# Split early loading of two late weight slots, with the norm's throwaway squares moved over spent constants

A Trainium2 kernel in raw Bass, reviewed for correctness before it was run.

## The reference

~~~python
import math
import jax, jax.numpy as jnp
from jax import lax
import numpy as np
D_MODEL = 1024
BATCH = 1
SEQ = 256
DEPTH = 2
HEAD_DIM = 64
SWA_HEADS = 6
SWA_KV_HEADS = 2
SWA_WINDOW = 128
SWA_BLOCK = 128
SSD_HEADS = 6
SSD_HEAD_DIM = 64
SSD_D_INNER = SSD_HEADS * SSD_HEAD_DIM
SSD_GROUPS = 2
SSD_STATE = 64
SSD_CONV = 5
SSD_CHUNK = 128
DIFF_HEADS = 4
DIFF_QK_DIM = 32
DIFF_V_DIM = 2 * DIFF_QK_DIM
DIFF_Q_BLOCK = 128
N_ALIBI_HEADS = SWA_HEADS + DIFF_HEADS
A_Q_DIM = SWA_HEADS * HEAD_DIM
A_KV_DIM = SWA_KV_HEADS * HEAD_DIM
SSD_BC_DIM = SSD_GROUPS * SSD_STATE
SSD_CONV_DIM = SSD_D_INNER + 2 * SSD_BC_DIM
SSD_DT_DIM = 2 * SSD_HEADS
DIFF_QK_WIDTH = DIFF_HEADS * 2 * DIFF_QK_DIM
DIFF_V_WIDTH = DIFF_HEADS * DIFF_V_DIM
D_IN = A_Q_DIM + 2 * A_KV_DIM + SSD_D_INNER + SSD_CONV_DIM + SSD_DT_DIM + 2 * DIFF_QK_WIDTH + DIFF_V_WIDTH
D_MIX = A_Q_DIM + SSD_D_INNER + DIFF_V_WIDTH
N_EXPERT_GROUPS = 4
EXPERTS_PER_GROUP = 8
N_EXPERTS = N_EXPERT_GROUPS * EXPERTS_PER_GROUP
EXPERT_TOP_K = 2
D_FF_EXPERT = 512
NORM_EPS = 1e-6
kernel_name = 'hymba_style_hybrid_encoder_hmoe'
def rms_norm(x, w):
    xf = x.astype(jnp.float32)
    y = xf * lax.rsqrt(jnp.mean(xf * xf, axis=-1, keepdims=True) + NORM_EPS)
    return (y * w.astype(jnp.float32)).astype(x.dtype)
def alibi_slopes():
    return jnp.exp2(-8.0 * jnp.arange(1, N_ALIBI_HEADS + 1, dtype=jnp.float32) / N_ALIBI_HEADS)
def windowed_gqa_sink(q, k, v, sink, slopes):
    b, s = q.shape[0], q.shape[1]
    nb = s // SWA_BLOCK
    rep = SWA_HEADS // SWA_KV_HEADS
    f32 = jnp.float32
    qb = q.reshape(b, nb, SWA_BLOCK, SWA_KV_HEADS, rep, HEAD_DIM)
    pad = ((0, 0), (SWA_BLOCK, SWA_BLOCK), (0, 0), (0, 0))
    kp = jnp.pad(k, pad).reshape(b, nb + 2, SWA_BLOCK, SWA_KV_HEADS, HEAD_DIM)
    vp = jnp.pad(v, pad).reshape(b, nb + 2, SWA_BLOCK, SWA_KV_HEADS, HEAD_DIM)
    def band(t):
        return jnp.concatenate([t[:, :-2], t[:, 1:-1], t[:, 2:]], axis=2)
    kb, vb = band(kp), band(vp)
    scores = jnp.einsum('bnqgrd,bnkgd->bngrqk', qb, kb).astype(f32) * (HEAD_DIM ** -0.5)
    qi = jnp.arange(SWA_BLOCK)[:, None]
    kj = jnp.arange(3 * SWA_BLOCK)[None, :]
    rel = qi - kj + SWA_BLOCK
    kpos = jnp.arange(nb)[:, None] * SWA_BLOCK - SWA_BLOCK + jnp.arange(3 * SWA_BLOCK)[None, :]
    valid = (jnp.abs(rel) <= SWA_WINDOW)[None] & ((kpos >= 0) & (kpos < s))[:, None, :]
    bias = -slopes.astype(f32).reshape(SWA_KV_HEADS, rep)[:, :, None, None] * jnp.abs(rel).astype(f32)
    scores = jnp.where(valid[None, :, None, None], scores + bias[None, None], -jnp.inf)
    sink_l = sink.astype(f32).reshape(1, 1, SWA_KV_HEADS, rep, 1, 1)
    m = jnp.maximum(jnp.max(scores, axis=-1, keepdims=True), sink_l)
    p = jnp.exp(scores - m)
    denom = jnp.sum(p, axis=-1, keepdims=True) + jnp.exp(sink_l - m)
    probs = (p / denom).astype(v.dtype)
    out = jnp.einsum('bngrqk,bnkgd->bnqgrd', probs, vb)
    return out.reshape(b, s, SWA_HEADS * HEAD_DIM)
def diff_attention(q, k, v, lam_params, subln_w, slopes, lambda_init):
    b, s = q.shape[0], q.shape[1]
    nb = s // DIFF_Q_BLOCK
    f32 = jnp.float32
    lp = lam_params.astype(f32)
    lam = jnp.exp(jnp.sum(lp[0] * lp[1])) - jnp.exp(jnp.sum(lp[2] * lp[3])) + lambda_init
    qb = jnp.moveaxis(q.reshape(b, nb, DIFF_Q_BLOCK, DIFF_HEADS, 2, DIFF_QK_DIM), 1, 0)
    kpos = jnp.arange(s)
    sl = slopes.astype(f32)[None, :, None, None, None]
    def block(args):
        n, qn = args
        sc = jnp.einsum('bqhmd,bkhmd->bhmqk', qn, k).astype(f32) * (DIFF_QK_DIM ** -0.5)
        qpos = n * DIFF_Q_BLOCK + jnp.arange(DIFF_Q_BLOCK)
        dist = jnp.abs(qpos[:, None] - kpos[None, :]).astype(f32)
        a = jax.nn.softmax(sc - sl * dist, axis=-1)
        attn = (a[:, :, 0] - lam * a[:, :, 1]).astype(v.dtype)
        return jnp.einsum('bhqk,bkhd->bqhd', attn, v)
    out = lax.map(block, (jnp.arange(nb), qb))
    out = jnp.moveaxis(out, 0, 1).reshape(b, s, DIFF_HEADS, DIFF_V_DIM)
    out = rms_norm(out, subln_w) * (1.0 - lambda_init)
    return out.reshape(b, s, DIFF_HEADS * DIFF_V_DIM)
def ssd_chunked(x, dt, a, bm, cm):
    b, s, h, p = x.shape
    nc = s // SSD_CHUNK
    rep = h // SSD_GROUPS
    f32 = jnp.float32
    xdt = (x.astype(f32) * dt[..., None]).reshape(b, nc, SSD_CHUNK, h, p)
    da = jnp.cumsum((dt * a).reshape(b, nc, SSD_CHUNK, h), axis=2)
    bh = jnp.repeat(bm.astype(f32), rep, axis=2).reshape(b, nc, SSD_CHUNK, h, SSD_STATE)
    ch = jnp.repeat(cm.astype(f32), rep, axis=2).reshape(b, nc, SSD_CHUNK, h, SSD_STATE)
    lower = jnp.tril(jnp.ones((SSD_CHUNK, SSD_CHUNK), dtype=bool))[None, None, :, :, None]
    seg = da[:, :, :, None, :] - da[:, :, None, :, :]
    decay = jnp.exp(jnp.where(lower, seg, -jnp.inf))
    y_diag = jnp.einsum('bclsh,bcshp->bclhp', jnp.einsum('bclhn,bcshn->bclsh', ch, bh) * decay, xdt)
    to_end = jnp.exp(da[:, :, -1:, :] - da)
    states = jnp.einsum('bclhn,bclhp->bchpn', bh * to_end[..., None], xdt)
    chunk_decay = jnp.exp(da[:, :, -1, :])
    def step(carry, inp):
        st, dec = inp
        return carry * dec[:, :, None, None] + st, carry
    init = jnp.zeros((b, h, p, SSD_STATE), f32)
    _, prev = lax.scan(step, init, (jnp.moveaxis(states, 1, 0), jnp.moveaxis(chunk_decay, 1, 0)))
    prev = jnp.moveaxis(prev, 0, 1)
    y_off = jnp.einsum('bclhn,bchpn->bclhp', ch * jnp.exp(da)[..., None], prev)
    return (y_diag + y_off).reshape(b, s, h, p).astype(x.dtype)
def ssd_mixer(z, xbc, dt_raw, conv_w, conv_b, dt_bias, a_log, d_skip, norm_w):
    b, s = z.shape[0], z.shape[1]
    f32 = jnp.float32
    half = SSD_CONV // 2
    xbc = lax.conv_general_dilated(xbc, conv_w[:, None, :], window_strides=(1,), padding=[(half, half)],
                                   dimension_numbers=('NWC', 'WIO', 'NWC'), feature_group_count=SSD_CONV_DIM)
    xbc = jax.nn.silu(xbc + conv_b)
    xs, bm, cm = jnp.split(xbc, [SSD_D_INNER, SSD_D_INNER + SSD_BC_DIM], axis=-1)
    xs = xs.reshape(b, s, SSD_HEADS, SSD_HEAD_DIM)
    bm = bm.reshape(b, s, SSD_GROUPS, SSD_STATE)
    cm = cm.reshape(b, s, SSD_GROUPS, SSD_STATE)
    dt = jax.nn.softplus(dt_raw.astype(f32).reshape(b, s, 2, SSD_HEADS) + dt_bias.astype(f32))
    a = -jnp.exp(a_log.astype(f32))
    y_fwd = ssd_chunked(xs, dt[:, :, 0], a[0], bm, cm)
    def flip(t):
        return jnp.flip(t, axis=1)
    y_bwd = flip(ssd_chunked(flip(xs), flip(dt[:, :, 1]), a[1], flip(bm), flip(cm)))
    y = y_fwd + y_bwd + d_skip[:, None] * xs
    y = y.reshape(b, s, SSD_D_INNER) * jax.nn.silu(z)
    return rms_norm(y, norm_w)
def hierarchical_moe(h, w_rg, b_rg, w_re, b_re, w_gate, w_up, w_down):
    b, s, d = h.shape
    f32 = jnp.float32
    t = h.reshape(b * s, d)
    g_logits = (t @ w_rg + b_rg).astype(f32)
    g_sel = jnp.argmax(g_logits, axis=-1)
    g_gate = jnp.take_along_axis(jax.nn.softmax(g_logits, axis=-1), g_sel[:, None], axis=-1)
    e_logits = (t @ w_re + b_re).astype(f32).reshape(-1, N_EXPERT_GROUPS, EXPERTS_PER_GROUP)
    e_in = jnp.take_along_axis(e_logits, g_sel[:, None, None], axis=1)[:, 0]
    top_p, top_i = lax.top_k(jax.nn.softmax(e_in, axis=-1), EXPERT_TOP_K)
    combine = g_gate * top_p / jnp.sum(top_p, axis=-1, keepdims=True)
    expert_id = g_sel[:, None] * EXPERTS_PER_GROUP + top_i
    weights = jnp.sum(jax.nn.one_hot(expert_id, N_EXPERTS, dtype=f32) * combine[..., None], axis=1)
    weights = weights.astype(t.dtype)
    out = jnp.zeros_like(t)
    for gi in range(N_EXPERT_GROUPS):
        sl = slice(gi * EXPERTS_PER_GROUP, (gi + 1) * EXPERTS_PER_GROUP)
        hg = jnp.einsum('td,edf->tef', t, w_gate[sl])
        hu = jnp.einsum('td,edf->tef', t, w_up[sl])
        act = jax.nn.silu(hg) * hu * weights[:, sl, None]
        out = out + jnp.einsum('tef,efd->td', act, w_down[sl])
    return out.reshape(b, s, d)
def setup_inputs(seed: int = 0) -> dict:
    key = jax.random.key(seed)
    ks = jax.random.split(key, 24)
    f32 = jnp.float32
    def nrm(k, shape, scale):
        return jax.random.normal(k, shape, f32) * scale
    def gain(k, shape):
        return 1.0 + 0.02 * jax.random.normal(k, shape, f32)
    dt0 = jnp.exp(jax.random.uniform(ks[7], (DEPTH, 2, SSD_HEADS), f32, math.log(1e-3), math.log(1e-1)))
    return {
        'x': nrm(ks[0], (BATCH, SEQ, D_MODEL), 1.0),
        'attn_norm_w': gain(ks[1], (DEPTH, D_MODEL)),
        'w_in': nrm(ks[2], (DEPTH, D_MODEL, D_IN), D_MODEL ** -0.5),
        'swa_sink': nrm(ks[3], (DEPTH, SWA_HEADS), 0.5),
        'ssd_conv_w': nrm(ks[4], (DEPTH, SSD_CONV, SSD_CONV_DIM), SSD_CONV ** -0.5),
        'ssd_conv_b': nrm(ks[5], (DEPTH, SSD_CONV_DIM), 0.02),
        'ssd_dt_bias': dt0 + jnp.log(-jnp.expm1(-dt0)),
        'ssd_a_log': jnp.log(jax.random.uniform(ks[8], (DEPTH, 2, SSD_HEADS), f32, 1.0, 16.0)),
        'ssd_d': gain(ks[9], (DEPTH, SSD_HEADS)),
        'ssd_norm_w': gain(ks[10], (DEPTH, SSD_D_INNER)),
        'diff_lambda': nrm(ks[11], (DEPTH, 4, DIFF_QK_DIM), 0.1),
        'diff_subln_w': gain(ks[12], (DEPTH, DIFF_V_DIM)),
        'w_out': nrm(ks[13], (DEPTH, D_MIX, D_MODEL), D_MIX ** -0.5),
        'ffn_norm_w': gain(ks[14], (DEPTH, D_MODEL)),
        'w_router_group': nrm(ks[15], (DEPTH, D_MODEL, N_EXPERT_GROUPS), D_MODEL ** -0.5),
        'b_router_group': nrm(ks[16], (DEPTH, N_EXPERT_GROUPS), 0.01),
        'w_router_expert': nrm(ks[17], (DEPTH, D_MODEL, N_EXPERTS), D_MODEL ** -0.5),
        'b_router_expert': nrm(ks[18], (DEPTH, N_EXPERTS), 0.01),
        'w_gate': nrm(ks[19], (DEPTH, N_EXPERTS, D_MODEL, D_FF_EXPERT), D_MODEL ** -0.5),
        'w_up': nrm(ks[20], (DEPTH, N_EXPERTS, D_MODEL, D_FF_EXPERT), D_MODEL ** -0.5),
        'w_down': nrm(ks[21], (DEPTH, N_EXPERTS, D_FF_EXPERT, D_MODEL), D_FF_EXPERT ** -0.5),
        'final_norm_w': gain(ks[22], (D_MODEL,)),
    }
def reference(x, attn_norm_w, w_in, swa_sink, ssd_conv_w, ssd_conv_b, ssd_dt_bias, ssd_a_log, ssd_d,
              ssd_norm_w, diff_lambda, diff_subln_w, w_out, ffn_norm_w, w_router_group, b_router_group,
              w_router_expert, b_router_expert, w_gate, w_up, w_down, final_norm_w):
    b, s = x.shape[0], x.shape[1]
    slopes = alibi_slopes()
    swa_slopes, diff_slopes = slopes[:SWA_HEADS], slopes[SWA_HEADS:]
    sizes = [A_Q_DIM, A_KV_DIM, A_KV_DIM, SSD_D_INNER, SSD_CONV_DIM, SSD_DT_DIM,
             DIFF_QK_WIDTH, DIFF_QK_WIDTH, DIFF_V_WIDTH]
    offsets = [int(o) for o in np.cumsum(sizes)[:-1]]
    for l in range(DEPTH):
        h = rms_norm(x, attn_norm_w[l])
        proj = h @ w_in[l]
        a_q, a_k, a_v, b_z, b_xbc, b_dt, c_q, c_k, c_v = jnp.split(proj, offsets, axis=-1)
        y_a = windowed_gqa_sink(a_q.reshape(b, s, SWA_HEADS, HEAD_DIM),
                                a_k.reshape(b, s, SWA_KV_HEADS, HEAD_DIM),
                                a_v.reshape(b, s, SWA_KV_HEADS, HEAD_DIM), swa_sink[l], swa_slopes)
        y_b = ssd_mixer(b_z, b_xbc, b_dt, ssd_conv_w[l], ssd_conv_b[l], ssd_dt_bias[l], ssd_a_log[l],
                        ssd_d[l], ssd_norm_w[l])
        lambda_init = 0.8 - 0.6 * math.exp(-0.3 * l)
        y_c = diff_attention(c_q.reshape(b, s, DIFF_HEADS, 2, DIFF_QK_DIM),
                             c_k.reshape(b, s, DIFF_HEADS, 2, DIFF_QK_DIM),
                             c_v.reshape(b, s, DIFF_HEADS, DIFF_V_DIM),
                             diff_lambda[l], diff_subln_w[l], diff_slopes, lambda_init)
        x = x + jnp.concatenate([y_a, y_b, y_c], axis=-1) @ w_out[l]
        h = rms_norm(x, ffn_norm_w[l])
        x = x + hierarchical_moe(h, w_router_group[l], b_router_group[l], w_router_expert[l],
                                 b_router_expert[l], w_gate[l], w_up[l], w_down[l])
    return rms_norm(x, final_norm_w)
_drawn_inputs = setup_inputs
def setup_inputs(seed=0):
    import zlib
    import numpy as np
    out = dict(_drawn_inputs(seed))
    spreads = {}
    factors = {'swa_sink': 4.771,
     'diff_subln_w': 9.645,
     'b_router_group': 8.607,
     'b_router_expert': 9.336,
     'final_norm_w': 22.726,
     'ssd_d': 3.683,
     'ssd_norm_w': 2.834,
     'ffn_norm_w': 3.366}
    for name, (base, spread) in spreads.items():
        noise = np.random.default_rng([zlib.crc32(name.encode()), seed]).standard_normal(out[name].shape)
        drawn = base * np.exp(spread * noise) if base else spread * noise
        out[name] = __import__('jax').numpy.asarray(drawn.astype(out[name].dtype))
    for name, factor in factors.items():
        out[name] = (out[name] * factor).astype(out[name].dtype)
    return out
~~~

## The kernel before

This version passed the check below.

Parts that the change does not touch are left out, as marked.

~~~python
import math
from contextlib import ExitStack
import concourse.bass as bass
from concourse import mybir
ALU = mybir.AluOpType
ACT = mybir.ActivationFunctionType
AX_X = mybir.AxisListType.X
F32 = mybir.dt.float32
BF16 = mybir.dt.bfloat16
I32 = mybir.dt.int32
P = 128
DEPTH, SEQ, D = 2, 256, 1024
TT = SEQ // P
KC = D // P
EPS = 1e-6
NEG = -1e30
A_H, A_KV, A_D = 6, 2, 64
REP = A_H // A_KV
WINDOW = 128
S_H, S_P, S_N, S_G, TAPS = 6, 64, 64, 2, 5
S_IN = S_H * S_P
S_REP = S_H // S_G
C_H, C_QK, C_V = 4, 32, 64
A_Q, A_K = A_H * A_D, A_KV * A_D
S_CONV = S_IN + 2 * S_G * S_N
CC = S_CONV // P
O_AQ = 0
O_AK = O_AQ + A_Q
O_AV = O_AK + A_K
O_Z = O_AV + A_K
O_XBC = O_Z + S_IN
O_DT = O_XBC + S_CONV
O_CQ = O_DT + 2 * S_H
O_CK = O_CQ + 2 * C_H * C_QK
O_CV = O_CK + 2 * C_H * C_QK
D_IN = O_CV + C_H * C_V
D_MIX = A_Q + S_IN + C_H * C_V
MC = D_MIX // P
SLOPE = [2.0 ** (-8.0 * (i + 1) / (A_H + C_H)) for i in range(A_H + C_H)]
A_SCALE, C_SCALE = A_D ** -0.5, C_QK ** -0.5
W_IN_PIECES = [[(O_XBC, 512)], [(O_XBC + 512, O_CQ - O_XBC - 512), (O_CV, D_IN - O_CV)], [(O_AQ, O_AV)], [(O_AV, O_XBC - O_AV)],
               [(O_CQ, O_CV - O_CQ)]]
IN_WIDTH = [sum(w for _, w in piece) for piece in W_IN_PIECES]
DC = 2 * S_H + C_H * C_V
W_OUT_PIECES = [(0, 512), (512, 512)]
OUT_ROWS = MC // 2
PIECES = len(W_IN_PIECES) + len(W_OUT_PIECES)
PW = 512
NG, EPG = 4, 8
NE = NG * EPG
FF = 512
FC = FF // P
SLOTS = 32
NQ = P // SLOTS
GQ, DQ = FF // NQ, D // NQ
MORE = SEQ // SLOTS - 1
HALF = KC // 2
SUM_ORDER = (0, 2, 3, 1)
CHUNK = KC * PW
RING, LATE, REACH = 8, 3, 7
EDGES = (0, NE - 1)
WEIGHTS = ([("in", n) for n in range(len(W_IN_PIECES))] + [("out", n) for n in range(len(W_OUT_PIECES))]
           + [(part, e) for e in range(NE) for part in (("front", "back", "down") if e in EDGES else ("gate", "up", "down"))])
PLACE = {c: n for n, c in enumerate(WEIGHTS)}
SPLIT = PLACE["front", 0] + RING + LATE
SPARE_E = WEIGHTS[SPLIT][1]
assert WEIGHTS[SPLIT][0] == "down"
ALL = [(li, part, n) for li in range(DEPTH) for part, n in WEIGHTS]
K_AN, K_FN, K_CW, K_CB = 0, KC, 2 * KC, 2 * KC + CC * TAPS
NCOL = K_CB + CC
ROWS = 3 * 32 + 2 * S_H
R_SN = 0
R_SL = R_SN + S_IN
ROW0 = R_SL + C_V
R_D = 0
R_DTB = R_D + S_H
R_AL = R_DTB + 2 * S_H
R_SK = R_AL + 2 * S_H
R_LP = R_SK + A_H
R_LI = R_LP + 4 * C_QK
R_RB = R_LI + 2
NROW = R_RB + NG + NE
NROUTER = KC + 3
ORDER = """
# ... lines 85 to 94 left out
STEPS = [(name, *map(int, index)) for name, *index in (step.split(".") for step in ORDER.split())]
ON_PE = {"xT", "rs", "xbc", "dc", "cq", "aq", "ak", "cum", "xs", "cB", "cumT", "rows", "aS", "cS", "y", "v", "z", "pT", "ck", "oa", "od",
         "sS", "yn", "oS", "cn", "outA", "outC", "outB", "fT", "lk", "seed", "cnt", "rank", "ov", "busy"}
ON_DVE = {"ya", "xc2", "wt", "cnt", "sq", "xbc", "cq", "aq", "ak", "ck", "par", "lam", "dt", "dta", "conv", "silu", "cum", "cb", "row", "sc", "nm",
          "z", "zs", "y", "sS", "yn", "oS", "cn", "sd", "rs2", "lg", "rank", "ov"}
ON_ACT = {"sq", "rs", "par", "lam", "dta", "cumT", "silu", "seg", "sc", "v", "zs", "yq", "pT", "dc", "oa", "od",
          "xT", "xs", "cb", "sa", "xn2", "route"}
FT_ON_ACT = (3,)
def shared(step):
    return step[0] == "fT"
def on(engine, step):
    if engine == "pe":
        return step[0] in ON_PE
    if shared(step):
        return (step[1] in FT_ON_ACT) == (engine == "act")
    if engine == "dve" and step == ("oS", 0):
        return False
    return step[0] in (ON_DVE if engine == "dve" else ON_ACT)
COUNT = {e: {} for e in ("pe", "act", "dve")}
for _e in COUNT:
    for _s in STEPS:
        if on(_e, _s):
            COUNT[_e][_s] = len(COUNT[_e]) + 1
def piece_of(step):
    kind = step[0]
    if kind in ("outA", "outC", "outB"):
        return len(W_IN_PIECES) + (kind == "outB")
    return {"xbc": int(step[-1] == 4), "dc": 1, "aq": 2, "ak": 2, "v": 3, "z": 3, "cq": 4, "ck": 4}.get(kind)
USERS = [[step for step in COUNT["pe"] if piece_of(step) == n] for n in range(PIECES)]
FREED_BY = [steps[-1] for steps in USERS]
HT_USERS = [step for step in COUNT["pe"] if piece_of(step) in range(len(W_IN_PIECES))]
LATE_FREED_BY = [("y", S_H // 2 - 1), ("outB", NQ - 1), ("lk", NQ - 1)]
def freed_when(li, part, n):
    if part in ("in", "out"):
        return (li, 0, PE_PLACE[FREED_BY[n if part == "in" else len(W_IN_PIECES) + n]])
    return (li, 1 + n, {"front": 0, "down": 2}.get(part, 1))
def place_chunks():
    slot_of, held_by = {}, {}
    free = [((-1, 0, 0), s, None) for s in range(RING)]
    for li, part, n in ALL:
        if (part, n) == WEIGHTS[0]:
            free = [f for f in free if f[1] < RING]
            free += [((li, 0, PE_PLACE[step]), RING + i, ("late", i)) for i, step in enumerate(LATE_FREED_BY)]
        at_home = part in ("in", "out") or (part, n) == ("front", 0)
        usable = [f for f in free if f[1] < RING] if at_home else free
        if part == "up":
            usable = [f for f in usable if abs(f[1] - slot_of[li, "gate", n]) <= REACH]
        pick = min(usable, key=lambda f: f[0])
        free.remove(pick)
        slot_of[li, part, n], held_by[li, part, n] = pick[1], pick[2]
        when = freed_when(li, part, n)
        free.append((when, pick[1], (li, part, n)))
    return slot_of, held_by
PE_PLACE = {step: i for i, step in enumerate(COUNT["pe"])}
SLOT_OF, HELD_BY = place_chunks()
TRANSFERS = {c: len(W_IN_PIECES[c[2]]) if c[1] == "in" else 2 if c[1] in ("front", "back") else 1 for c in ALL}
USES = {c: TRANSFERS[c] + sum(TRANSFERS[b] for b in ALL[:i] if SLOT_OF[b] == SLOT_OF[c]) for i, c in enumerate(ALL)}
def reader(step):
    if shared(step):
        return "act" if step[1] in FT_ON_ACT else "dve"
    return "dve" if step[0] in ("xbc", "cq", "aq", "ak", "ck", "cum", "cb", "z", "sc", "y", "sS", "yn", "oS", "cn", "lg", "cnt", "rank", "ov") else "act"
PE_STEPS = list(COUNT["pe"])
BUSY = (5, 2)
FIRST_OUT = min(PE_STEPS.index(("outA", 0)), PE_STEPS.index(("outC", 0)))
AT = {step: i for i, step in enumerate(STEPS)}
HEAD = [i % A_KV * REP + i // A_KV for i in range(A_H)]
def tenants(step):
    if step[0] == "aS":
        return [("sc", A_KV * step[1] + i) for i in range(A_KV)]
    if step[0] == "cS":
        return [("sc", A_H + 4 * step[1] + i) for i in range(4)]
    if step[0] == "cB":
        return [("cb", g) for g in range(S_G)]
    if step[0] == "rows":
        return [("seg", 2 * step[1] + a, d) for a in range(2) for d in range(2)]
    if step[0] == "oS":
        return [("oS", 1)] * (1 - step[1])
    if step[0] == "busy":
        return []
    if step[0] == "lk":
        return [("lg",)] * (step[1] == 0)
    return [step]
def read_at(tenant):
    at = AT[tenant]
    if tenant[0] == "pT" and tenant[1] >= 2:
        h = tenant[1]
        at = max(at, AT["oa", min(h // 2 - 1, 2)] if h < A_H + 2 else AT["od", 0])
    return at
BANK, HELD = {}, {}
_held_by = {}
for _i, _s in enumerate(PE_STEPS):
    if _s[0] == "seed":
        continue
    for _t in tenants(_s):
# ... lines 189 to 192 left out
        else:
            _b = min(range(0 if _i < FIRST_OUT and _s[0] != "oS" else 4, 8), key=lambda k: (read_at(_held_by[k]) if k in _held_by else -1, k))
        BANK[_t] = _b
        if _b in _held_by and _s[0] not in ("outC", "outB"):
            HELD.setdefault(_s, []).append(_held_by[_b])
        _held_by[_b] = _t
def build_encoder(nc, x_in, cols, rows, w_in, w_out, w_router, w_gate, w_up, w_down, final_w, out):
    with ExitStack() as ctx:
        def sem(name):
            return ctx.enter_context(nc.semaphore(name))
        base = [-(-nc.sbuf_base // 64) * 64]
        def sb(name, shape, dt=F32, at=None):
            size = math.prod(shape[1:]) * (2 if dt == BF16 else 4)
            here = at[0] if at is not None else base[0]
# ... lines 207 to 234 left out
        E = [[sb(f"E{i}{d}", [P, 3, P], at=q) for d in range(2)] for i in range(2)]
        CBf = [sb("CBf0", [P, 3, P], at=q)]
        q = [late[0] + 4 * (TT * D + TT * S_IN + 3 * SEQ)]
        CBf.append(sb("CBf1", [P, 3, P], at=q))
        assert q[0] <= late[1]
        q = [late[1]]
        hT = sb("hT", [P, KC, SEQ], at=q)
        mixT = hT
        aqT = sb("aqT", [P, REP, SEQ], at=q)
        akT = sb("akT", [P, SEQ], at=q)
        cqT = sb("cqT", [P, 2, SEQ], at=q)
# ... lines 246 to 248 left out
        PAD = SEQ + TAPS - 1
# ... lines 250 to 263 left out
        slwc = sb("slwc", [P, 1], at=m)
        sq0 = sb("sq0", [P, 2 * C_H], at=m)
        st = sb("st", [P, 32], at=m)
        root = sb("root", [P, 4 * TT], at=m)
        root_row = sb("root_row", [P, SEQ], at=m)
        dts = sb("dts", [P, TT, 2 * S_H], at=m)
        dta = sb("dta", [P, TT, ROWS], at=m)
        sp = sb("sp", [P, 4, TT * 2 * S_H], at=m)
        cum = sb("cum", [P, TT, 3, 2 * S_H], at=m)
        den = sb("den", [P, 14, TT], at=m)
        low = sb("low", [P, 14, TT], at=m)
        sunk = sb("sunk", [P, A_H, TT], at=m)
        aneg = sb("aneg", [P, 2 * S_H], at=m)
        taps = sb("taps", [P, CC * (TAPS + 1)], at=m)
        nsink = sb("nsink", [P, A_H], at=m)
        lam = sb("lam", [P, 4], at=m)
        lpt = sb("lpt", [P, 2, C_QK], at=m)
        wr = sb("wr", [P, KC, NG + NE], at=m)
        upto = sb("upto", [P, P], at=m)
        since = sb("since", [P, P], at=m)
        before = sb("before", [P, P], at=m)
        ones = sb("ones", [P, P], at=m)
        dist = sb("dist", [P, TT * P + P], at=m)
        distw = sb("distw", [P, TT * P + P], at=m)
        q = [arena]
        squares = sb("squares", [P, TT, D], at=q)
        hT2 = sb("hT2", [P, KC, SEQ], at=q)
        assert q[0] <= base[0]
        m2 = [base[0]]
        xh = sb("xh", [P, TT, D], at=m2)
        st2 = sb("st2", [P, 8], at=m2)
        part = sb("part", [P, TT, NQ], at=m2)
        fnw = sb("fnw", [P, KC], at=m2)
        choice = m2[0]
        lgt = sb("lgt", [P, TT, NG + NE], at=m2)
        ga = sb("ga", [P, 4, TT, NG], at=m2)
        gs = sb("gs", [P, 12, TT], at=m2)
        em = sb("em", [P, 2, TT, NE], at=m2)
        ta = sb("ta", [P, TT, NE], at=m2)
        oh = sb("oh", [P, 2, TT, NE], at=m2)
        sel = sb("sel", [P, TT, NE], at=m2)
        q = [choice]
        Pw = [sb(f"Pw{i}", [P, TT, P], at=q) for i in range(2)]
        m2[0] = max(m2[0], q[0])
        R = sb("R", [P, TT, NE], at=m2)
        W = sb("W", [P, TT, NE], at=m2)
        cnt = sb("cnt", [NE, 2 + MORE], at=m2)
        Pb = [sb(f"Pb{i}", [P, TT, SLOTS], at=m2) for i in range(2)]
        m2[0] = -(-m2[0] // 512) * 512
        spare = sb("spare", [P, CHUNK // 2], at=m2)
        PwT = [sb(f"PwT{i}", [P, TT, P], at=scratch) for i in range(2)]
        PwTx = sb("PwTx", [P, TT, P], at=scratch)
        xg = [sb(f"xg{i}", [P, KC, SLOTS], at=scratch) for i in range(2)]
        ysb = sb("ysb", [P, DQ], at=scratch)
        ysbx = sb("ysbx", [P, DQ], at=scratch)
        th = sb("th", [P, GQ], at=scratch)
        actT = sb("actT", [P, P], at=scratch)
        assert scratch[0] <= x_end
        m3 = [late[0]]
        fw = sb("fw", [P, D], at=m3)
        fin = sb("fin", [P, TT, D], at=m3)
        assert max(m[0], m2[0], m3[0]) <= nc.sbuf_usable_end, (m[0], m2[0], m3[0], nc.sbuf_usable_end)
        ps = [ctx.enter_context(nc.psum_tensor(f"ps{i}", [P, 512], F32)) for i in range(8)]
# ... lines 327 to 334 left out
        M = {n: sem(n) for n in names}
        V = {n: sem("extra_" + n) for n in names}
# ... lines 337 to 339 left out
        NCONST = [3 + 14 * (li + 1) for li in range(DEPTH)]
        def nth(li, who, *steps):
            return li * len(COUNT[who]) + max(COUNT[who][step] for step in steps)
        def chunk(li, part, n):
            slot = SLOT_OF[li, part, n]
            return slot, landed[slot], 16 * USES[li, part, n]
        def gate_half(li, e):
            return 0 if e in EDGES else int(chunk(li, "gate", e)[0] > chunk(li, "up", e)[0]) * GQ
        def passes_before(eng, e):
            return eng.value_load(more[0:1, NE + e:NE + e + 1], min_val=0, max_val=DEPTH * 2 * SEQ // SLOTS)
# ... lines 350 to 354 left out
        def _(sp_):
            x_v = x_in.rearrange("o (t p) d -> p (o t) d", p=P)
            sp_.dma_start(x[:, :, :], x_v).then_inc(x_loaded, 16)
            def load(li, part, n):
                slot, signal, _ = chunk(li, part, n)
                to = ring[:, slot, :]
                if part == "in":
                    to = to[:, 0:KC * IN_WIDTH[n]].rearrange("p (k n) -> p k n", k=KC)
                    for c0, w in W_IN_PIECES[n][1:]:
                        sp_.dma_start(to[:, :, IN_WIDTH[n] - w:], w_in[li, :, c0:c0 + w].rearrange("(k p) n -> p k n", p=P)
                                      ).then_inc(signal, 16)
                    c0, w = W_IN_PIECES[n][0]
                    to, src = to[:, :, 0:w], w_in[li, :, c0:c0 + w].rearrange("(k p) n -> p k n", p=P)
                    if n == 0:
                        sp_.dma_start(to[:, 0:HALF, :], src[:, 0:HALF, :]).then_inc(head_landed, 16)
                        to, src = to[:, HALF:, :], src[:, HALF:, :]
                elif part == "out":
                    to = to.rearrange("p (c n) -> p c n", c=OUT_ROWS)
                    src = w_out[li, n * OUT_ROWS * P:(n + 1) * OUT_ROWS * P, :].rearrange("(c p) n -> p c n", p=P)
                elif part == "down":
                    src = w_down[li, n, :, :].rearrange("(p c) d -> p (c d)", c=FC)
                    if n == SPARE_E:
                        to, src = to[:, FC // 2 * D:], src[:, FC // 2 * D:]
                    elif n == NE - 1:
                        half = FC // 2 * D
                        sp_.dma_start(to[:, 0:half], src[:, 0:half]).then_inc(last_down_half, 16)
                        to, src = to[:, half:], src[:, half:]
                elif part in ("gate", "up"):
                    src = (w_gate if part == "gate" else w_up)[li, n, :, :].rearrange("(p k) f -> p (k f)", k=KC)
                else:
                    k0 = HALF * FF * (part == "back")
                    for h, w in enumerate((w_gate, w_up)):
                        src = w[li, n, :, :].rearrange("(p k) f -> p (k f)", k=KC)[:, k0:k0 + HALF * FF]
                        sp_.dma_start(to[:, h * HALF * FF:(h + 1) * HALF * FF], src).then_inc(signal, 16)
                    return
                sp_.dma_start(to, src).then_inc(signal, 16)
            def wait_freed(li, holder):
                if holder[0] == "late":
                    step = LATE_FREED_BY[holder[1]]
                    sp_.wait_ge(done["pe"], nth(li, "pe", step))
                    if step[0] == "y":
                        sp_.wait_ge(done["dve"], nth(li, "dve", step))
                    elif step[0] == "lk":
                        sp_.wait_ge(done["dve"], nth(li, "dve", ("rs2",)))
                    return
                li, part, n = holder
                if part in ("in", "out"):
                    step = FREED_BY[n if part == "in" else len(W_IN_PIECES) + n]
                    sp_.wait_ge(done["pe"], nth(li, "pe", step))
                elif part == "front":
                    sp_.wait_ge(M["front_mm"], len(EDGES) * li + EDGES.index(n) + 1)
                else:
                    sp_.wait_ge(M["down_mm" if part == "down" else "hidden_mm"], li * NE + n + 1)
            def load_params(li):
                sp_.dma_start(colp[:, :], cols[li, :, :]).then_inc(params_ready, 16)
                sp_.dma_start(rowp[:, :], rows[li, ROW0:ROW0 + NROW].partition_broadcast(P)).then_inc(params_ready, 16)
            def load_wr(li):
                sp_.dma_start(wr[:, :, :], w_router[li, :, :].rearrange("(k p) n -> p k n", p=P)).then_inc(wr_ready, 16)
            def load_router(li):
                for b in range(KC):
                    sp_.dma_start(fnk[b::KC, :], cols[li, :, K_FN + b:K_FN + b + 1].rearrange("(k a) o -> a (k o)", k=KC),
                                  allow_slow_non_contiguous=True
                                  ).then_inc(router_ready, 16)
                sp_.dma_start(snw[:, :], rows[li, R_SN:R_SN + S_IN].rearrange("(c p) -> p c", p=P), allow_slow_non_contiguous=True
                              ).then_inc(router_ready, 16)
                for half in range(2):
                    sp_.dma_start(slw[half * C_V:(half + 1) * C_V, :], rows[li, R_SL:R_SL + C_V].rearrange("(p o) -> p o", o=1),
                                  allow_slow_non_contiguous=True).then_inc(router_ready, 16)
            for li in range(DEPTH):
                for i, (part, n) in enumerate(WEIGHTS):
                    if i == SPLIT:
                        sp_.wait_ge(done["pe"], nth(li, "pe", ("ov",)))
                        sp_.dma_start(spare[:, :], w_down[li, SPARE_E, :, :].rearrange("(p c) d -> p (c d)", c=FC)[:, 0:FC // 2 * D]
                                      ).then_inc(spare_landed, 16)
                    if HELD_BY[li, part, n] is not None:
                        wait_freed(li, HELD_BY[li, part, n])
                    if li == 0 and i == 0:
                        load_params(0)
                    load(li, part, n)
                    if li == 0 and i == RING - 1:
                        load_router(0)
                        load_wr(0)
                    if li > 0 and i == PIECES - 1:
                        sp_.wait_ge(M["down_mm"], (li - 1) * NE + SPARE_E + 1)
                        load_wr(li)
                    if li + 1 < DEPTH and i == PLACE["front", 0] + RING + LATE - 1:
                        sp_.wait_ge(done["dve"], nth(li, "dve", ("lg",)))
                        sp_.wait_ge(done["act"], nth(li, "act", ("xn2",)))
                        load_params(li + 1)
                        load_router(li + 1)
            sp_.wait_ge(bank_summed, DEPTH * NQ)
            sp_.dma_start(fw[:, :], final_w.partition_broadcast(P)).then_inc(fw_loaded, 16)
            out_v = out.rearrange("o (t p) d -> p (o t) d", p=P)
            for t in range(TT):
                sp_.wait_ge(final_dve, t + 2)
                sp_.dma_start(out_v[:, t, :], fin[:, t, :]).then_inc(stored, 16)
            sp_.wait_ge(stored, 16 * TT)
        @block.gpsimd
        def _(pool):
# ... lines 454 to 470 left out
            for li in range(DEPTH):
                if li > 0:
                    pool.wait_ge(M["down_mm"], (li - 1) * NE + SPARE_E + 1)
                for t in (upto, since, before, ones):
                    put(g.memset(t[:, :], 1.0))
                put(g.iota(dist[:, :], pattern=[[-1, TT * P + P]], base=P, channel_multiplier=1,
# ... lines 477 to 503 left out
        def _(pe):
# ... lines 505 to 516 left out
            def hidden(S, tokens, li, e):
                if e in EDGES:
                    for half, part in enumerate(("front", "back")):
                        slot, signal, count = chunk(li, part, e)
                        both = ring[:, slot, :].rearrange("p (h n) -> p h n", h=2)
                        pe.wait_ge(signal, count)
                        for k in range(HALF):
                            for j in range(NQ):
                                o = k * FF + j * GQ
                                last = mm(b_gate[j * SLOTS:(j + 1) * SLOTS, 0:2 * GQ], tokens[:, half * HALF + k, :],
                                          both[:, :, o:o + GQ], start=(half + k == 0), stop=(half == 1 and k == HALF - 1))
                        last.then_inc(S["hidden_mm" if half else "front_mm"], 1)
                    return
                (a, a_signal, a_count), (b, b_signal, b_count) = chunk(li, "gate", e), chunk(li, "up", e)
# ... lines 531 to 538 left out
                last.then_inc(S["hidden_mm"], 1)
            def down(S, li, e):
                slot, signal, count = chunk(li, "down", e)
                if e == NE - 1:
# ... lines 543 to 545 left out
                else:
                    pe.wait_ge(signal, count)
                for c in range(FC):
                    if e == SPARE_E and e < NE - 1 and c == FC // 2:
                        pe.wait_ge(signal, count)
                    w = spare if e == SPARE_E and c < FC // 2 else ring[:, slot, :]
                    if e == NE - 1 and c == FC // 2:
                        pe.wait_ge(signal, count)
                    for j in range(NQ):
                        o = c * D + j * DQ
# ... lines 556 to 565 left out
            for li in range(DEPTH):
                def piece(n, step=None):
                    part = ("in", n) if n < len(W_IN_PIECES) else ("out", n - len(W_IN_PIECES))
                    slot, signal, count = chunk(li, *part)
                    if n == 0 and step == HT_USERS[0]:
                        pe.wait_ge(head_landed, 16 * (li + 1))
                    elif step is None or step == USERS[n][0]:
                        pe.wait_ge(signal, count)
                    if part[0] == "out":
                        return ring[:, slot, :].rearrange("p (c n) -> p c n", c=OUT_ROWS)
# ... lines 576 to 580 left out
                for s in steps:
# ... lines 582 to 692 left out
                    elif kind == "oS":
                        c = s[1]
                        pe.wait_ge(done["act"], nth(li, "act", ("od", c)))
                        sums = ps[BANK["oS", 1]]
                        for t in range(TT):
                            o = c * TT * 2 + t * 2
                            last = mm(sums[:, o:o + 2], zT[:, c, t * P:(t + 1) * P], heads[:, :], start=True, stop=True)
                    elif kind == "cn":
                        n = 2 * TT * 2
                        pe.wait_ge(done["dve"], nth(li, "dve", ("oS", 1)))
                        for c in range(2):
                            for t in range(TT):
# ... lines 705 to 747 left out
                    elif kind in ("outA", "outC", "outB"):
# ... lines 749 to 755 left out
                        elif s == ("outB", 0):
                            pe.wait_ge(done["dve"], nth(li, "dve", ("cn",)))
                        for t in range(TT):
                            for c in range(*{"outA": (0, REP), "outC": (REP, 2 * REP), "outB": (2 * REP, MC)}[kind]):
# ... lines 760 to 798 left out
                    if li > 0 and s == HT_USERS[0]:
                        continue
                    last.then_inc(done["pe"], 2 if li > 0 and s == ("rs",) else 1)
                first = li * NE
                pe.wait_ge(done["act"], nth(li, "act", ("xn2",)))
# ... lines 804 to 841 left out
            for li in range(DEPTH):
                for e in range(NE):
# ... lines 844 to 847 left out
                    with pe.Fori(0, more_e) as j:
# ... lines 849 to 858 left out
                        pe.wait_ge(V["actT_ready"], i)
                        down(V, li, e)
                        pe.wait_ge(V["places_copied"], i)
                        pe.wait_ge(V["y_copied"], i)
# ... lines 863 to 866 left out
        def _(act):
            A = nc.scalar.activation
            act.wait_ge(ident_ready, 2)
            A(tmp[:, 0:1], ident[:, 0:1], ACT.Square)
            act.wait_ge(x_loaded, 16)
            def act_tanh(S, li, e, n):
# ... lines 873 to 875 left out
            def y_copy(S, y, n):
                act.wait_ge(S["down_mm"], n)
                A(y[:, :], b_y[:, 0:DQ], ACT.Copy).then_inc(S["y_copied"], 1)
            def places_copy(S, to, n):
                act.wait_ge(S["places_mm"], n)
                A(to[:, :, :].rearrange("p t c -> p (t c)"), b_places[:, 0:SEQ], ACT.Copy).then_inc(S["places_copied"], 1)
            for li in range(DEPTH):
                if li > 0:
                    act.wait_ge(sums_read_dve, 2 * li)
                for s in STEPS:
                    if not on("act", s):
                        continue
                    kind = s[0]
                    bank = ps[BANK[s]] if s in BANK else None
                    act.drain()
                    if kind in ON_PE:
                        act.wait_ge(done["pe"], nth(li, "pe", s))
                    if kind == "sq":
                        last = A(xn[:, 1, :], x[:, 1, :], ACT.Square, accum_out=root[:, 1:2])
                    elif kind == "sa":
                        j = s[1]
                        cs = slice(j * DQ, (j + 1) * DQ)
                        act.wait_ge(done["dve"], nth(li, "dve", ("xc2", j)))
                        for t in range(TT):
                            last = A(squares[:, t, cs], xh[:, t, cs], ACT.Square, accum_out=part[:, t, j:j + 1])
                    elif kind == "rs":
                        last = A(root_row[:, :], bank[:, 0:SEQ], ACT.Copy)
                    elif kind == "xT":
                        if s[1] == 0:
                            act.wait_ge(params_ready, (li + 1) * 16 * 2)
                        for a in range(2):
                            k = 2 * s[1] + a
                            last = A(hT[:, k, :], bank[:, a * SEQ:(a + 1) * SEQ], ACT.Copy, scale=colp[:, K_AN + k:K_AN + k + 1])
                    elif kind == "xn2":
                        act.wait_ge(done["dve"], nth(li, "dve", ("rs2",)))
                        A(fnw[:, :], colp[:, K_FN:K_FN + KC], ACT.Copy)
                        act.wait_ge(done["pe"], nth(li, "pe", ("fT", KC // 2 - 1)))
                        for t in range(TT):
                            last = A(xh[:, t, :], xh[:, t, :], ACT.Copy, scale=st2[:, TT + t:TT + t + 1])
                    elif kind == "par":
                        act.wait_ge(params_ready, (li + 1) * 16 * 2)
                        last = A(aneg[:, :], rowp[:, R_AL:R_AL + 2 * S_H], ACT.Exp)
                    elif kind == "lam":
# ... lines 919 to 943 left out
                    elif kind == "yq":
                        act.wait_ge(done["dve"], nth(li, "dve", ("y", s[1])))
                        last = A(zT[:, s[1], :], yT[:, s[1], :], ACT.Square)
                    elif kind == "cumT":
                        last = A(cumT[0:ROWS, :, :].rearrange("p d t -> p (d t)"), bank[0:ROWS, :], ACT.Copy)
# ... lines 949 to 969 left out
                    elif kind == "pT":
                        h = s[1]
                        if h >= 2:
# ... lines 973 to 976 left out
                            else:
                                act.wait_ge(done["pe"], nth(li, "pe", ("od", 0)))
                        last = A(ptb[h % 2][:, :, :].rearrange("p a b -> p (a b)"), bank[:, :], ACT.Copy)
                    elif kind == "oa":
# ... lines 981 to 1018 left out
                for j in (2, 3):
                    act.wait_ge(bank_summed, NQ * li + SUM_ORDER.index(j) + 1)
                    A(x[:, :, j * DQ:(j + 1) * DQ], ps[j][:, :].rearrange("p (t c) -> p t c", t=TT), ACT.Copy).then_inc(sums_read_act, 1)
            act.drain()
            A(xh[:, 0, D // 2:], x[:, 0, D // 2:], ACT.Square, accum_out=part[:, 0, 1:2])
            A(xh[:, 1, D // 2:], x[:, 1, D // 2:], ACT.Square, accum_out=part[:, 1, 1:2]).then_inc(final_act, 1)
        @block.vector
        def _(dve):
# ... lines 1027 to 1075 left out
            def activate(S, li, e, n):
# ... lines 1077 to 1081 left out
                dve.drain()
                v.transpose(actT[:, :].rearrange("p (c s) -> p c s", c=FC), th[:, :].rearrange("p (q c) -> p c q", c=FC)
                            ).then_inc(S["actT_ready"], 1)
            def tokens_ready(S, to, n):
                dve.wait_ge(S["gather_mm"], n)
                v.transpose(to[:, :, :], b_prep[:, 0:DQ].rearrange("p (q k) -> p k q", k=KC))
                dve.drain()
                v.tensor_tensor(to[:, :, :], to[:, :, :], fnw[:, :].unsqueeze(2).broadcast_to([P, KC, SLOTS]), ALU.mult
                                ).then_inc(S["xg_ready"], 1)
            for li in range(DEPTH):
                if li > 0:
                    dve.wait_ge(sums_read_act, 2 * li)
                for s in STEPS:
                    if not on("dve", s):
                        continue
                    kind = s[0]
                    bank = ps[BANK[s]] if s in BANK else None
                    dve.drain()
                    if kind == "oS":
                        v.tensor_scalar(slwc[:, :], slw[:, :], rowp[:, R_LI + 1:R_LI + 2], None, ALU.mult)
                        first = den[:, A_H::2, :].rearrange("p (c a) t -> p c t a", c=2)
                        v.tensor_tensor(sq0[:, :].rearrange("p (c t a) -> p c t a", c=2, t=TT), first, first, ALU.mult)
                        dve.drain()
                    if kind in ON_PE:
                        dve.wait_ge(done["pe"], nth(li, "pe", s))
                    if kind == "sq":
                        v.scalar_tensor_tensor(xn[:, 0, :], x[:, 0, :], 1.0, x[:, 0, :], ALU.mult, ALU.mult,
                                               accum_out=root[:, 0:1])
                        dve.wait_ge(done["act"], nth(li, "act", ("sq",)))
                        last = rsqrt(root, TT, 1.0 / D)
                    elif kind == "sd":
                        cs = slice((NQ - 1) * DQ, D)
                        for t in range(TT):
                            last = v.scalar_tensor_tensor(squares[:, t, cs], xh[:, t, cs], 1.0, xh[:, t, cs], ALU.mult, ALU.mult,
                                                          accum_out=part[:, t, NQ - 1:NQ])
                    elif kind == "rs2":
                        dve.wait_ge(done["act"], nth(li, "act", ("sa", NQ - 2)))
                        v.tensor_reduce(st2[:, 0:TT], part[:, :, :], AX_X, ALU.add)
                        last = rsqrt(st2, TT, 1.0 / D)
                    elif kind == "xc2":
                        j = s[1]
                        cs = slice(j * DQ, (j + 1) * DQ)
                        dve.wait_ge(done["pe"], nth(li, "pe", ("outB", j)))
                        last = v.tensor_tensor(xh[:, :, cs], ps[j][:, :].rearrange("p (t c) -> p t c", t=TT), x[:, :, cs], ALU.add)
                    elif kind == "par":
                        dve.wait_ge(consts_ready, NCONST[li])
                        dve.wait_ge(done["act"], nth(li, "act", ("par",)))
                        v.tensor_scalar(taps[:, :], colp[:, K_CW:NCOL], 0.5, None, ALU.mult)
                        v.tensor_scalar(nsink[:, :], rowp[:, R_SK:R_SK + A_H], -1.0, None, ALU.mult)
                        v.memset(dta[:, :, :], 0.0)
                        v.memset(xpad[:, :, 0:TAPS // 2], 0.0)
                        v.memset(xpad[:, :, TAPS // 2 + SEQ:], 0.0)
                        for a in range(2):
                            r = slice(a * S_P, (a + 1) * S_P)
                            v.tensor_copy(dcol[r, :], rowp[r, R_D + a:R_D + S_H:2])
                        lp = rowp[:, R_LP:R_LP + 4 * C_QK].rearrange("p (a b d) -> p a b d", a=2, b=2)
                        v.tensor_tensor(lpt[:, :, :], lp[:, :, 0, :], lp[:, :, 1, :], ALU.mult)
                        dve.drain()
                        v.tensor_scalar(aneg[:, :], aneg[:, :], -1.0, None, ALU.mult)
                        dve.drain()
                        last = v.tensor_reduce(lam[:, 0:2], lpt[:, :, :], AX_X, ALU.add)
                    elif kind in ("xbc", "cq", "aq", "ak", "ck"):
# ... lines 1144 to 1146 left out
                        if kind in ("aq", "cq"):
                            q0 = s[1] + (REP if kind == "cq" else 0)
                            last = v.scalar_tensor_tensor(to, bank[:, 0:SEQ], qscale[:, q0:q0 + 1], root_row[:, :], ALU.mult, ALU.mult)
                        else:
# ... lines 1151 to 1235 left out
                    elif kind == "sc":
                        u = s[1]
                        dve.wait_ge(done["pe"], nth(li, "pe", ("aS", u // A_KV) if u < A_H else ("cS", (u - A_H) // 4)))
                        if u >= 3:
                            w = u - 3
# ... lines 1241 to 1302 left out
                    elif kind == "lg":
                        n = NG + NE
                        dve.wait_ge(done["pe"], nth(li, "pe", ("lk", NQ - 1)))
                        for t in range(TT):
                            v.scalar_tensor_tensor(lgt[:, t, :], bank[:, t * n:(t + 1) * n], st2[:, 2 + t:3 + t],
# ... lines 1308 to 1412 left out
def kernel(**inputs):
# ... lines 1414 to 1434 left out
    for name, v in given.items():
        v = np.ascontiguousarray(v)
        arrays[f"in_{name}"] = v
        args.append(nc.dram_tensor(f"in_{name}", v.shape, mybir.dt.from_np(v.dtype), kind="ExternalInput").ap())
    args.append(nc.dram_tensor("out", (1, SEQ, D), F32, kind="ExternalOutput").ap())
# ... lines 1440 to 1442 left out
~~~

## The change

Two of the three late ring slots share memory with attention buffers and were filled only after the last of those buffers was free. The change loads each of their first chunks in two halves. The half whose attention buffers die first is fetched early, behind its own waits. To free half of the last slot sooner, the discarded elementwise squares of the second norm move to memory held by `upto`, `since`, `dist` and `distw`, while `before` and `ones` move ahead of them so that they survive.

~~~diff
--- before.py
+++ after.py
@@ -144,11 +144,15 @@
         slot_of[li, part, n], held_by[li, part, n] = pick[1], pick[2]
         when = freed_when(li, part, n)
         free.append((when, pick[1], (li, part, n)))
     return slot_of, held_by
+EARLY_HALF = {1: 1, 2: 0}
 PE_PLACE = {step: i for i, step in enumerate(COUNT["pe"])}
 SLOT_OF, HELD_BY = place_chunks()
-TRANSFERS = {c: len(W_IN_PIECES[c[2]]) if c[1] == "in" else 2 if c[1] in ("front", "back") else 1 for c in ALL}
+HALVED = {c: h[1] for c, h in HELD_BY.items() if h is not None and h[0] == "late" and h[1] in EARLY_HALF}
+LATE_CHUNK = {late: c[1:] for c, late in HALVED.items()}
+EARLY_AT = {1: PLACE[LATE_CHUNK[1]] - 1, 2: PLACE[LATE_CHUNK[1]]}
+TRANSFERS = {c: 2 if c in HALVED else len(W_IN_PIECES[c[2]]) if c[1] == "in" else 2 if c[1] in ("front", "back") else 1 for c in ALL}
 USES = {c: TRANSFERS[c] + sum(TRANSFERS[b] for b in ALL[:i] if SLOT_OF[b] == SLOT_OF[c]) for i, c in enumerate(ALL)}
 def reader(step):
     if shared(step):
         return "act" if step[1] in FT_ON_ACT else "dve"
@@ -278,16 +282,17 @@
         nsink = sb("nsink", [P, A_H], at=m)
         lam = sb("lam", [P, 4], at=m)
         lpt = sb("lpt", [P, 2, C_QK], at=m)
         wr = sb("wr", [P, KC, NG + NE], at=m)
+        before = sb("before", [P, P], at=m)
+        ones = sb("ones", [P, P], at=m)
+        unread = sb("unread", [P, 2 * TT, DQ], at=[m[0]])
         upto = sb("upto", [P, P], at=m)
         since = sb("since", [P, P], at=m)
-        before = sb("before", [P, P], at=m)
-        ones = sb("ones", [P, P], at=m)
         dist = sb("dist", [P, TT * P + P], at=m)
         distw = sb("distw", [P, TT * P + P], at=m)
         q = [arena]
-        squares = sb("squares", [P, TT, D], at=q)
+        q[0] += CHUNK // 2 * 4
         hT2 = sb("hT2", [P, KC, SEQ], at=q)
         assert q[0] <= base[0]
         m2 = [base[0]]
         xh = sb("xh", [P, TT, D], at=m2)
@@ -387,16 +392,25 @@
                         src = w[li, n, :, :].rearrange("(p k) f -> p (k f)", k=KC)[:, k0:k0 + HALF * FF]
                         sp_.dma_start(to[:, h * HALF * FF:(h + 1) * HALF * FF], src).then_inc(signal, 16)
                     return
                 sp_.dma_start(to, src).then_inc(signal, 16)
+            def load_half(li, part, n, half):
+                slot, signal, _ = chunk(li, part, n)
+                w = {"gate": w_gate, "up": w_up, "down": w_down}[part][li, n, :, :].rearrange("(p k) f -> p (k f)", k=KC if part != "down" else FC)
+                r = slice(half * CHUNK // 2, (half + 1) * CHUNK // 2)
+                sp_.dma_start(ring[:, slot, r], w[:, r]).then_inc(signal, 16)
+            def wait_dead(li, late):
+                if late == 1:
+                    sp_.wait_ge(done["pe"], nth(li, "pe", ("aS", REP - 1), ("cS", 1)))
+                else:
+                    sp_.wait_ge(done["dve"], nth(li, "dve", ("cn",)))
+                    sp_.wait_ge(done["pe"], nth(li, "pe", ("od", 1), ("oS", 1)))
             def wait_freed(li, holder):
                 if holder[0] == "late":
                     step = LATE_FREED_BY[holder[1]]
                     sp_.wait_ge(done["pe"], nth(li, "pe", step))
                     if step[0] == "y":
                         sp_.wait_ge(done["dve"], nth(li, "dve", step))
-                    elif step[0] == "lk":
-                        sp_.wait_ge(done["dve"], nth(li, "dve", ("rs2",)))
                     return
                 li, part, n = holder
                 if part in ("in", "out"):
                     step = FREED_BY[n if part == "in" else len(W_IN_PIECES) + n]
@@ -425,13 +439,20 @@
                     if i == SPLIT:
                         sp_.wait_ge(done["pe"], nth(li, "pe", ("ov",)))
                         sp_.dma_start(spare[:, :], w_down[li, SPARE_E, :, :].rearrange("(p c) d -> p (c d)", c=FC)[:, 0:FC // 2 * D]
                                       ).then_inc(spare_landed, 16)
+                    for late, before_i in EARLY_AT.items():
+                        if i == before_i:
+                            wait_dead(li, late)
+                            load_half(li, *LATE_CHUNK[late], EARLY_HALF[late])
                     if HELD_BY[li, part, n] is not None:
                         wait_freed(li, HELD_BY[li, part, n])
                     if li == 0 and i == 0:
                         load_params(0)
-                    load(li, part, n)
+                    if (li, part, n) in HALVED:
+                        load_half(li, part, n, 1 - EARLY_HALF[HALVED[li, part, n]])
+                    else:
+                        load(li, part, n)
                     if li == 0 and i == RING - 1:
                         load_router(0)
                         load_wr(0)
                     if li > 0 and i == PIECES - 1:
@@ -896,9 +917,9 @@
                         j = s[1]
                         cs = slice(j * DQ, (j + 1) * DQ)
                         act.wait_ge(done["dve"], nth(li, "dve", ("xc2", j)))
                         for t in range(TT):
-                            last = A(squares[:, t, cs], xh[:, t, cs], ACT.Square, accum_out=part[:, t, j:j + 1])
+                            last = A(unread[:, t, :], xh[:, t, cs], ACT.Square, accum_out=part[:, t, j:j + 1])
                     elif kind == "rs":
                         last = A(root_row[:, :], bank[:, 0:SEQ], ACT.Copy)
                     elif kind == "xT":
                         if s[1] == 0:
@@ -1111,9 +1132,9 @@
                         last = rsqrt(root, TT, 1.0 / D)
                     elif kind == "sd":
                         cs = slice((NQ - 1) * DQ, D)
                         for t in range(TT):
-                            last = v.scalar_tensor_tensor(squares[:, t, cs], xh[:, t, cs], 1.0, xh[:, t, cs], ALU.mult, ALU.mult,
+                            last = v.scalar_tensor_tensor(unread[:, 2 + t, :], xh[:, t, cs], 1.0, xh[:, t, cs], ALU.mult, ALU.mult,
                                                           accum_out=part[:, t, NQ - 1:NQ])
                     elif kind == "rs2":
                         dve.wait_ge(done["act"], nth(li, "act", ("sa", NQ - 2)))
                         v.tensor_reduce(st2[:, 0:TT], part[:, :, :], AX_X, ALU.add)
~~~

## The check

The check is the build for the chip, then a run in the instruction-level simulator with its race detector on. The run must end, and the outputs must be finite and agree with the reference within bounds. The ways it can end:

A. it passes
B. a data race: two accesses to the same memory (SBUF, PSUM or DRAM) that nothing orders, a PSUM bank conflict among them
C. a semaphore race: a wait that different increments can meet, or an increment or clear that is not ordered with a wait and can change what the wait sees
D. deadlock or hang: instructions wait on each other for ever, whether the build finds the cycle, the simulator stops, or the run times out
E. NaN or inf turns up in an output or on the way
F. wrong values: finite, but they differ from the reference by more than the check allows
G. a read of memory that was never written or still holds another tile's data, or an access out of bounds
H. the build refuses the kernel: no space, an operand or instruction that the hardware rules do not allow, or a check of the builder such as low-precision accumulation
I. the chip stops the program with an error

## The review, before the run

**Which chunks are halved.** Places 0–6 are the in/out pieces and place 7 is `front 0`. Places 8–14 take the five input slots, late 0 and `out 0`. At `outB 3`, late 1 ties with `out 1` and wins because it sits earlier in `free`. So late 1 gets `down 2` (place 15), `out 1`'s slot gets `gate 3`, and late 2 gets `up 3` (place 17).

`LATE_CHUNK` keeps one entry per late slot, so both layers must agree. In layer 0 the gate is in slot 6 and the up in slot 10. Replaying the FIFO to layer 1, `out 1` lands in the slot of the input piece freed last in layer 0. `REACH` 7 admits slot 10 if that slot is 3 or 4, meaning `v`/`z` or `cq`/`ck` is the last piece used. That fits the load order, though `ORDER` is hidden.

**Counts.** `TRANSFERS` becomes 2 for the halved chunks, and `load_half` adds 16 to `landed[slot]` twice. PE waits for 32 beyond the slot's earlier total, so either arrival order of the halves is safe. Earlier waits on that semaphore are long past. `down 3`'s spare split is not in `HALVED`.

**Late 1, early half 1.** `hT`/`mixT` is 8·256·4 = 8192 bytes, exactly half a slot. The second half starts at `aqT`, followed by `akT` and `cqT`. `ckT` is presumably the hidden remainder, which makes 8192 bytes. Their PE readers are `aS` and `cS`; `wait_dead` takes the later of `("aS", REP - 1)` and `("cS", 1)`. Half 0 still waits for `outB 3`, the last `mixT` reader.

**Late 2, early half 0.** This is the old `squares` area plus hidden attention buffers. The load waits for DVE `cn` and for PE `od 1` and `oS 1`. By place 15 SP has also passed the waits for late 0 (`y`, on PE and DVE) and for `out 0` (the last `outA`/`outC`). `zT`, the transposed probabilities and `yT` are therefore finished if they live here. The other half is `hT2`, whose offset is kept by `q[0] += CHUNK // 2 * 4`. Its last reader is `lk 3`, so dropping the `rs2` wait is sound once `squares` is gone.

**`unread`.** It is 4·256·4 = 4096 bytes, and `upto`, `since`, `dist`, `distw` total 512+512+1536+1536 = 4096. It ends exactly at the old limit.
- ACT writes rows 0–1 and DVE writes rows 2–3, so the two never overlap.
- Repeated ACT writes are separated by `act.drain()` at each step.
- The first ACT write waits for DVE `xc2`, which waits for PE `outB`, so earlier `cum` and `sc` reads are done.
- The pool's writes precede through DVE's `consts_ready` wait.
- The later `spare` DMA waits for PE `ov`, downstream of `rs2` and `lg`. Layer 1's pool rewrite waits for `down_mm`.

**`before` and `ones`.** They move down by 1024 bytes but stay within the range the constants already used. The pool rewrites that range in layer 1 while experts still run, so it is already clear of `R`, `W` and `Pb`.

**Deadlock.** Every load needed for `cn` (pieces, params, router columns) is issued before place 14, so the new SP waits cannot block their own producers.

**Shapes and names.** `w_down` as `(p k) f` with k=4 matches the old layout, and gate/up use k=8. The loop variable `late` shadows the outer list only inside the sync function, which does not otherwise use it. Numerics are unchanged, because only `accum_out` is consumed.

**Least trust.** `wait_dead(li, 2)` and the reuse of `dist`/`upto`: a hidden reader, such as the `busy` step, could touch these bytes after the stated waits. Nothing visible does.

Chances: A 0.80, B 0.11, C 0.01, D 0.02, E 0.01, F 0.02, G 0.01, H 0.02, I 0.00.

Forecast: A

## The result

The version passed the check.

## An earlier try

An earlier version of this change failed with a data race:

~~~text
RaceCondition: Single-core race (core 0)
WRITE(distw_115) without proper synchronization with prior op WRITE(distw_115) which is Activation instruction #139, but this WRITE is only synchronized with Activation instructions through #138.
Prior Instruction I-14665 : ACT Activation wait:S[dve_step_done]>=83 out=[dt.float32@distw_115_set:[[384, 128], [1, 256]], dt.float32@part_119_set:[[8, 128], [1, 1]]] in=[dt.float32@xh_117_set:[[2048, 128], [1, 256]], 0, 1, 0] func=ActivationFunctionType.Square 
Current Instruction I-14666 : ACT Activation out=[dt.float32@distw_115_set:[[384, 128], [1, 256]], dt.float32@part_119_set+4:[[8, 128], [1, 1]]] in=[dt.float32@xh_117_set+1024:[[2048, 128], [1, 256]], 0, 1, 0] func=ActivationFunctionType.Square  update:S[act_step_done]++1
~~~

From that version to this one:

~~~diff
--- before.py
+++ after.py
@@ -277,22 +277,23 @@
         den = sb("den", [P, 14, TT], at=m)
         low = sb("low", [P, 14, TT], at=m)
         sunk = sb("sunk", [P, A_H, TT], at=m)
         aneg = sb("aneg", [P, 2 * S_H], at=m)
         taps = sb("taps", [P, CC * (TAPS + 1)], at=m)
         nsink = sb("nsink", [P, A_H], at=m)
         lam = sb("lam", [P, 4], at=m)
         lpt = sb("lpt", [P, 2, C_QK], at=m)
         wr = sb("wr", [P, KC, NG + NE], at=m)
+        before = sb("before", [P, P], at=m)
+        ones = sb("ones", [P, P], at=m)
+        unread = sb("unread", [P, 2 * TT, DQ], at=[m[0]])
         upto = sb("upto", [P, P], at=m)
         since = sb("since", [P, P], at=m)
-        before = sb("before", [P, P], at=m)
-        ones = sb("ones", [P, P], at=m)
         dist = sb("dist", [P, TT * P + P], at=m)
         distw = sb("distw", [P, TT * P + P], at=m)
         q = [arena]
         q[0] += CHUNK // 2 * 4
         hT2 = sb("hT2", [P, KC, SEQ], at=q)
         assert q[0] <= base[0]
         m2 = [base[0]]
         xh = sb("xh", [P, TT, D], at=m2)
         st2 = sb("st2", [P, 8], at=m2)
@@ -911,19 +912,19 @@
                     if kind in ON_PE:
                         act.wait_ge(done["pe"], nth(li, "pe", s))
                     if kind == "sq":
                         last = A(xn[:, 1, :], x[:, 1, :], ACT.Square, accum_out=root[:, 1:2])
                     elif kind == "sa":
                         j = s[1]
                         cs = slice(j * DQ, (j + 1) * DQ)
                         act.wait_ge(done["dve"], nth(li, "dve", ("xc2", j)))
                         for t in range(TT):
-                            last = A(distw[:, 0:DQ], xh[:, t, cs], ACT.Square, accum_out=part[:, t, j:j + 1])
+                            last = A(unread[:, t, :], xh[:, t, cs], ACT.Square, accum_out=part[:, t, j:j + 1])
                     elif kind == "rs":
                         last = A(root_row[:, :], bank[:, 0:SEQ], ACT.Copy)
                     elif kind == "xT":
                         if s[1] == 0:
                             act.wait_ge(params_ready, (li + 1) * 16 * 2)
                         for a in range(2):
                             k = 2 * s[1] + a
                             last = A(hT[:, k, :], bank[:, a * SEQ:(a + 1) * SEQ], ACT.Copy, scale=colp[:, K_AN + k:K_AN + k + 1])
                     elif kind == "xn2":
@@ -1126,19 +1127,19 @@
                         dve.wait_ge(done["pe"], nth(li, "pe", s))
                     if kind == "sq":
                         v.scalar_tensor_tensor(xn[:, 0, :], x[:, 0, :], 1.0, x[:, 0, :], ALU.mult, ALU.mult,
                                                accum_out=root[:, 0:1])
                         dve.wait_ge(done["act"], nth(li, "act", ("sq",)))
                         last = rsqrt(root, TT, 1.0 / D)
                     elif kind == "sd":
                         cs = slice((NQ - 1) * DQ, D)
                         for t in range(TT):
-                            last = v.scalar_tensor_tensor(dist[:, 0:DQ], xh[:, t, cs], 1.0, xh[:, t, cs], ALU.mult, ALU.mult,
+                            last = v.scalar_tensor_tensor(unread[:, 2 + t, :], xh[:, t, cs], 1.0, xh[:, t, cs], ALU.mult, ALU.mult,
                                                           accum_out=part[:, t, NQ - 1:NQ])
                     elif kind == "rs2":
                         dve.wait_ge(done["act"], nth(li, "act", ("sa", NQ - 2)))
                         v.tensor_reduce(st2[:, 0:TT], part[:, :, :], AX_X, ALU.add)
                         last = rsqrt(st2, TT, 1.0 / D)
                     elif kind == "xc2":
                         j = s[1]
                         cs = slice(j * DQ, (j + 1) * DQ)
                         dve.wait_ge(done["pe"], nth(li, "pe", ("outB", j)))
~~~

## Which parts matter

Each of these was run through the same check:

- the change without its part at lines 397 to 429 (from `elif step[0] == "lk":`) of the kernel before: deadlocked ("DeadlockException: Deadlock detected! / simulate(): machine quiescent with 55 timeline(s) still parked — deadlock: /   core 0 I-14818: parked on SemWait { wait: SyncWait { sync_type: semaphore, id: 132, ant_name: Some("down_mm"), wait_mode: sem_ge_imm, wait_value: Some(3), wait_reg: None }, receive_overhead_ns: 8 }")

## Why

**The throwaway squares.** `unread` is written and never read; only `accum_out` is used. It still has to be free of overlapping writes. In the `sa` step, two ACT instructions (t = 0 and t = 1) run with no drain or wait between them, because `act.drain()` stands once at the head of each step.

The earlier try sent both to `distw[:, 0:DQ]`, and the race detector refused it. The two printed instructions write the same `distw` range. Their `xh` offsets are 0 and 1024 and their `part` offsets 0 and 4, which makes them t = 0 and t = 1 of `sa` with j = 0. The second was "only synchronized with Activation instructions through #138", and the first is #139.

The present line, `A(unread[:, t, :], ...)`, gives each t its own row of 1024 bytes. The DVE `sd` step has the same shape and uses `unread[:, 2 + t, :]`. Across steps, the drain orders the reuse of a row.

**Room for four rows.** Four rows need 4096 bytes. `dist` and `distw` hold 3072, so the rows also cover `upto` and `since`, 512 bytes each. `before` and `ones` now lie ahead of `unread`. In the old order, four rows starting at `upto` would have covered both of them and put squares there (not run; the readers are left out).

The first write follows `act.wait_ge(done["dve"], nth(li, "dve", ("xc2", j)))`, and `xc2` itself follows PE's `outB`. Layer 1's memsets wait for `down_mm` of the spare expert.

**The semaphore counts.** A halved chunk has `TRANSFERS` of 2, so PE's count for its slot rises by 32. Each half adds 16 through `load_half`. PE waits for the total, so the order in which the halves arrive does not matter.

The run with a part left out supports this. By line position, that part holds the removal of the `rs2` wait and the `EARLY_AT` loop. Without the loop, the late half is still loaded through `load_half`, but the early half never is.

In code order, SP issues one half of `down 2` at place 15. PE's wait in `down` for expert 2 asks for 32 with only 16 to come, ahead of the matmuls that would raise `down_mm` to 3. PE's expert loop is left out, so an earlier stop at the other halved chunk is not excluded. The printed timeline is parked on `down_mm` ≥ 3, behind PE. The value 3 is li·NE + n + 1 with li = 0 and n = 2, so it also agrees with `down 2` being the chunk in late slot 1. The message does not name the waiting engine.

**The early halves.** Late 1's half 1 is loaded after `aS` and `cS` are done on PE. Late 2's half 0 is loaded after DVE's `cn` and PE's `od 1` and `oS 1`. The other halves keep their old holders, `outB 3` and `lk 3`. The `rs2` wait could go because `squares` no longer lies in that slot. `q[0] += CHUNK // 2 * 4` advances by 8192 bytes, the size of the old `squares`, so `hT2` stays where it was.

The new SP waits close no cycle. They come at places 14 and 15, after all seven in and out pieces, and `cn` comes before `outB`, for which place 15 already had to wait.

**Not settled.** No run drops a single wait from `wait_dead`, so which of them are needed is not shown. Part of the slots' layout is in lines left out. The race detector's silence over the passing run is the evidence that no tenant was missed. Keeping the `rs2` wait while keeping the early loads was not run, and no timing is shown.

## On a chip

No chip run is shown. The early DMA halves overwrite bytes that engines have just read, and their safety rests on the step semaphores in the code; by the Trainium skill's PSUM page, an increment attached to an engine instruction fires when that instruction completes. How many extra expert passes run depends on the data, so other routings are open as well.

## The review in hindsight

The forecast was right. The step that a run bears on directly is the count: `TRANSFERS` becomes 2, `load_half` adds 16 twice, and PE waits for the total. The left-out run agrees, and it also fits the review's replay that places `down 2` in late slot 1.

One argument was incomplete. "Repeated ACT writes are separated by `act.drain()` at each step" covers different `sa` steps but not the two writes inside one step. The drain stands outside `for t in range(TT)`, so only the row index `t` keeps that pair apart. The review did name rows 0–1 for ACT, but used the split only to keep ACT and DVE apart. By the drain argument alone, the earlier try would have passed, and it raced.

## What to carry to other kernels

An output that nobody reads is still a write. When scratch is shrunk or moved, check the writes inside one step of one engine as well as those across steps, since a drain at the head of the step does not order the writes inside it. When one load is split into two transfers on a semaphore, match the consumer's count to both and check that both are issued on every path; here a missing half ended in deadlock.
